# A change to a kernel

A Trainium2 kernel in Tile for eight cores. Each change is traced through the code before it is run; then its result is given, and at the end why.

## The inputs

From the reference program:

~~~python
D_MODEL = 1024
BATCH = 1
SEQ = 2048
DEPTH = 1
CHUNK = 64
Q_BLOCK = 128
N_MIXERS = 3
D_FF = 4 * D_MODEL
EPS = 1e-6
A_HEADS = 8
A_HEAD_DIM = D_MODEL // (2 * A_HEADS)
A_V_DIM = 2 * A_HEAD_DIM
POOL_WINDOWS = (2, 4, 8, 16)
POOL_GROUP = D_MODEL // len(POOL_WINDOWS)
C_HEADS = 8
C_HEAD_DIM = D_MODEL // C_HEADS
C_KV_HEADS = 2
IDX_HEADS = 8
IDX_DIM = 64
TOPK_MAX = 256
C_SPLIT_SIZES = (C_HEADS * C_HEAD_DIM, C_KV_HEADS * C_HEAD_DIM, C_KV_HEADS * C_HEAD_DIM,
                 IDX_HEADS * IDX_DIM, IDX_DIM, IDX_HEADS)
C_IN = sum(C_SPLIT_SIZES)
kernel_name = "hybrid_diffattn_pool_dsa_trunk"
_drawn_inputs = setup_float32
def setup_float32(seed: int = 0) -> dict:
    key = jax.random.key(0)
    ks = jax.random.split(key, 24)
    f32 = jnp.float32
    nA, nB, nC = _n_layers_of(0), _n_layers_of(1), _n_layers_of(2)
    def w(k, shape, fan_in, gain=1.0):
        return jax.random.normal(k, shape, f32) * (gain * fan_in ** -0.5)
    def g(k, shape):
        return 1.0 + 0.02 * jax.random.normal(k, shape, f32)
    def lam(k, shape):
        return 0.1 * jax.random.normal(k, shape, f32)
    return {
        "x": jax.random.normal(ks[0], (BATCH, SEQ, D_MODEL), f32),
        "norm1_g": g(ks[1], (DEPTH, D_MODEL)),
        "norm2_g": g(ks[2], (DEPTH, D_MODEL)),
        "a_w_in": w(ks[3], (nA, D_MODEL, 3 * D_MODEL), D_MODEL),
        "a_q_norm_g": g(ks[4], (nA, A_HEAD_DIM)),
        "a_k_norm_g": g(ks[5], (nA, A_HEAD_DIM)),
        "a_lambda_q1": lam(ks[6], (nA, A_HEAD_DIM)),
        "a_lambda_k1": lam(ks[7], (nA, A_HEAD_DIM)),
        "a_lambda_q2": lam(ks[8], (nA, A_HEAD_DIM)),
        "a_lambda_k2": lam(ks[9], (nA, A_HEAD_DIM)),
        "a_subln_g": g(ks[10], (nA, A_V_DIM)),
        "a_w_out": w(ks[11], (nA, A_HEADS * A_V_DIM, D_MODEL), A_HEADS * A_V_DIM, 0.5),
        "b_w_group": w(ks[12], (nB, len(POOL_WINDOWS), POOL_GROUP, POOL_GROUP), POOL_GROUP),
        "b_scale": g(ks[13], (nB, D_MODEL)),
        "c_w_in": w(ks[14], (nC, D_MODEL, C_IN), D_MODEL),
        "c_q_norm_g": g(ks[15], (nC, C_HEAD_DIM)),
        "c_k_norm_g": g(ks[16], (nC, C_HEAD_DIM)),
        "c_w_out": w(ks[17], (nC, C_HEADS * C_HEAD_DIM, D_MODEL), C_HEADS * C_HEAD_DIM, 0.5),
        "mlp_w1": w(ks[18], (DEPTH, D_MODEL, D_FF), D_MODEL),
        "mlp_w2": w(ks[19], (DEPTH, D_FF, D_MODEL), D_FF, 0.5),
    }
def setup_float32(seed=0):
    import zlib
    import numpy as np
    out = dict(_drawn_inputs(seed))
    spreads = {}
    factors = {'norm1_g': 3.651,
     'norm2_g': 4.854,
     'a_q_norm_g': 7.743,
     'a_k_norm_g': 6.673,
     'a_lambda_q1': 5.427,
     'a_lambda_k2': 8.0,
     'a_subln_g': 6.43}
    for name, (base, spread) in spreads.items():
        noise = np.random.default_rng([zlib.crc32(name.encode()), seed]).standard_normal(out[name].shape)
        drawn = base * np.exp(spread * noise) if base else spread * noise
        out[name] = __import__('jax').numpy.asarray(drawn.astype(out[name].dtype))
    for name, factor in factors.items():
        out[name] = (out[name] * factor).astype(out[name].dtype)
    return out
def setup_inputs():
    return {k: jnp.asarray(v).astype(jnp.bfloat16) for k, v in setup_float32(0).items()}
~~~

## The kernel

This version passes the check below.

~~~python
from contextlib import ExitStack
import concourse.bass as bass
import concourse.tile as tile
from concourse import mybir
from concourse.kernels.custom_comms.mesh import (
    tile_mesh_allgather_device,
    tile_mesh_alltoall_device,
)
from concourse.masks import make_identity
F32 = mybir.dt.float32
BF = mybir.dt.bfloat16
FH = mybir.dt.float16
AF = mybir.ActivationFunctionType
OP = mybir.AluOpType
AX = mybir.AxisListType
GROUPS = [list(range(8))]
EPS = 1e-6
NEG = -1.0e30
BOUND = 32.0
BOUND_BITS = 0x42000000
PBUFS = 16
def input_shard_spec():
    return {}
def slow_attention(nc, sp, psS, psA, psT, qkv, ident, gqk, gsub, epsc, cvec, slow):
    qT = sp.tile([128, 2048], FH, name="qT_s")
    kT = sp.tile([128, 2048], FH, name="kT_s")
    v = sp.tile([128, 16, 128], BF, name="v_s")
    maskL = sp.tile([128, 128], BF, name="maskL")
    maskR = sp.tile([128, 128], BF, name="maskR")
    nc.vector.memset(maskL[:], 0.0)
    nc.vector.memset(maskR[:], 0.0)
    for r in (0, 64):
        nc.vector.memset(maskL[r : r + 1, 0:64], 1.0)
        nc.vector.memset(maskR[r : r + 1, 64:128], NEG)
    for c in range(4):
        qkv(c, sp, psA, psT, qT, kT, v, gqk)
    for i in range(16):
        W = (i + 1) * 128
        nch = (W + 511) // 512
        S = [sp.tile([128, 2048], F32, name="S", bufs=2) for m in range(2)]
        cm = sp.tile([128, 2, 4], F32, name="cm")
        for c in range(nch):
            w = min(512, W - c * 512)
            last = c == nch - 1
            ps = psS.tile([128, 2, 512], F32, name="s")
            for m in range(2):
                r = slice(m * 64, m * 64 + 64)
                nc.tensor.matmul(
                    ps[:, m, 0:w], lhsT=qT[r, i * 128 : (i + 1) * 128], rhs=kT[r, c * 512 : c * 512 + w],
                    start=True, stop=True, skip_group_check=True,
                )
            if last:
                for m in range(2):
                    r = slice(m * 64, m * 64 + 64)
                    nc.tensor.matmul(
                        ps[:, m, w - 128 : w], lhsT=maskL[r, :], rhs=maskR[r, :], start=False, stop=True,
                        skip_group_check=True,
                    )
            for m in range(2):
                nc.vector.tensor_scalar(
                    out=S[m][:, c * 512 : c * 512 + w], in0=ps[:, m, 0:w], scalar1=1.0, scalar2=-3.0e38,
                    op0=OP.mult, op1=OP.max, accum_out=cm[:, m, c : c + 1],
                )
        nm = sp.tile([128, 2], F32, name="nm")
        nc.vector.tensor_reduce(out=nm[:], in_=cm[:, :, 0:nch], op=OP.max, axis=AX.X, negate=True)
        P = [sp.tile([128, 2048], BF, name="P_s", bufs=2) for m in range(2)]
        l = sp.tile([128, 2], F32, name="l")
        for m in range(2):
            nc.scalar.activation(
                out=P[m][:, 0:W], in_=S[m][:, 0:W], func=AF.Exp, bias=nm[:, m : m + 1], scale=1.0,
                accum_out=l[:, m : m + 1],
            )
        rr = sp.tile([128, 2], F32, name="rr")
        nc.vector.reciprocal(out=rr[:], in_=l[:])
        nc.vector.tensor_tensor(out=rr[:], in0=rr[:], in1=cvec[:], op=OP.mult)
        dg = sp.tile([128, 2, 128], BF, name="dg")
        for m in range(2):
            nc.vector.tensor_scalar(
                out=dg[:, m, :], in0=ident[:], scalar1=rr[:, m : m + 1], scalar2=None, op0=OP.mult
            )
        po = psA.tile([128, 512], F32, name="acc")
        for c in range(nch):
            nk = min(4, i + 1 - c * 4)
            pt = psT.tile([128, 4, 128], F32, name="pt")
            for j in range(nk):
                for m in range(2):
                    nc.tensor.matmul(
                        pt[:, j, :], lhsT=P[m][:, (c * 4 + j) * 128 : (c * 4 + j + 1) * 128], rhs=dg[:, m, :],
                        start=m == 0, stop=m == 1,
                    )
            pd = sp.tile([128, 4, 128], BF, name="pd")
            nc.scalar.copy(out=pd[:, 0:nk, :], in_=pt[:, 0:nk, :])
            for j in range(nk):
                nc.tensor.matmul(
                    po[:, 0:128], lhsT=pd[:, j, :], rhs=v[:, c * 4 + j, :],
                    start=c == 0 and j == 0, stop=c * 4 + j == i,
                )
        junk = sp.tile([128, 128], BF, name="junk")
        os_ = sp.tile([128, 4], F32, name="os")
        nc.scalar.activation(out=junk[:], in_=po[:, 0:128], func=AF.Square, accum_out=os_[:, 0:1])
        nc.scalar.activation(out=os_[:, 1:2], in_=os_[:, 0:1], func=AF.Ln, scale=1.0 / 128, bias=epsc[:])
        nc.scalar.activation(out=os_[:, 2:3], in_=os_[:, 1:2], func=AF.Exp, scale=-0.5)
        on = sp.tile([128, 128], BF, name="on_s")
        nc.vector.tensor_scalar(out=on[:], in0=po[:, 0:128], scalar1=os_[:, 2:3], scalar2=None, op0=OP.mult)
        pot = psT.tile([128, 128], BF, name="pt")
        nc.tensor.transpose(pot[:], on[:], ident[:])
        nc.vector.tensor_scalar(out=slow[:, i, :], in0=pot[:], scalar1=gsub[:], scalar2=None, op0=OP.mult)
def kernel(tc, ins, outs):
    nc = tc.nc
    x = ins["x"][0]
    w_in = ins["a_w_in"][0].rearrange("(t p) f -> p t f", p=128)
    w_out = ins["a_w_out"][0].rearrange("(t p) f -> p t f", p=128)
    w1d = ins["mlp_w1"][0].rearrange("(t p) f -> p t f", p=128)
    w2d = ins["mlp_w2"][0].rearrange("(t p) f -> p t f", p=128)
    out = outs[0][0]
    es = ExitStack()
    pid = nc.scalar.partition_id()
    with es:
        cp = es.enter_context(tc.sbuf_pool(name="const", bufs=1))
        wp = es.enter_context(tc.sbuf_pool(name="wts", bufs=1))
        qes = ExitStack()
        qp = qes.enter_context(tc.sbuf_pool(name="qkv", bufs=1))
        nc.scalar.preload_act_table_set("natural_log_exp_and_others")
        xT = qp.tile([128, 8, 2048], BF, name="xT")
        for a, b in ((0, 256), (256, 512), (512, 1024), (1024, 1536), (1536, 2048)):
            nc.sync.dma_start_transpose(out=xT[:, :, a:b], in_=x[a:b, :])
        g1 = cp.tile([128, 8], BF, name="g1")
        nc.scalar.dma_start(out=g1[:], in_=ins["norm1_g"][0].rearrange("(t p) -> p t", p=128))
        gr = cp.tile([128, 2, 64], BF, name="gr")
        nc.scalar.dma_start(out=gr[:, 0, :], in_=ins["a_q_norm_g"][0].partition_broadcast(128))
        nc.scalar.dma_start(out=gr[:, 1, :], in_=ins["a_k_norm_g"][0].partition_broadcast(128))
        wq = qp.tile([128, 8, 512], BF, name="xsq", bufs=1)
        ws = qp.tile([128, 8, 384], FH, name="ws")
        for j in range(3):
            nc.scalar.dma_start(
                out=wq[:, :, j * 128 : (j + 1) * 128],
                in_=w_in[:, :, bass.ds(pid * 128 + j * 1024, 128)],
            )
        gq = cp.tile([128, 1], BF, name="gq")
        gk = cp.tile([128, 1], BF, name="gk")
        for half in range(2):
            sl = slice(half * 64, half * 64 + 64)
            nc.gpsimd.dma_start(out=gq[sl, :], in_=ins["a_q_norm_g"].rearrange("o p -> p o"))
            nc.gpsimd.dma_start(out=gk[sl, :], in_=ins["a_k_norm_g"].rearrange("o p -> p o"))
        gs = cp.tile([128, 1], BF, name="gs")
        nc.gpsimd.dma_start(out=gs[:], in_=ins["a_subln_g"].rearrange("o p -> p o"))
        lq = cp.tile([128, 4, 64], BF, name="lq")
        for j, n in enumerate(("a_lambda_q1", "a_lambda_k1", "a_lambda_q2", "a_lambda_k2")):
            nc.gpsimd.dma_start(out=lq[:, j, :], in_=ins[n][0].partition_broadcast(128))
        g2 = cp.tile([128, 1024], BF, name="g2")
        nc.sync.dma_start(out=g2[:], in_=ins["norm2_g"][0].partition_broadcast(128))
        xres = cp.tile([128, 2, 1024], BF, name="xres")
        for p in range(2):
            nc.scalar.dma_start(
                out=xres[:, p, :], in_=x[bass.ds(pid * 128 + p * 1024, 128), :]
            )
        ident = cp.tile([128, 128], BF, name="ident")
        make_identity(nc, ident[:])
        identh = cp.tile([128, 128], FH, name="identh")
        nc.vector.tensor_copy(out=identh[:], in_=ident[:])
        ones = cp.tile([128, 1], BF, name="ones")
        nc.vector.memset(ones[:], 1.0)
        epsc = cp.tile([128, 1], F32, name="epsc")
        nc.vector.memset(epsc[:], EPS)
        gp = cp.tile([128, 64], F32, name="gp")
        nc.vector.tensor_tensor(out=gp[:], in0=gr[:, 0, :], in1=gr[:, 1, :], op=OP.mult)
        bnd = cp.tile([128, 6], F32, name="bnd")
        nc.vector.tensor_reduce(out=bnd[:, 0:1], in_=gp[:], op=OP.max, axis=AX.X)
        nc.vector.tensor_reduce(out=bnd[:, 1:2], in_=gp[:], op=OP.min, axis=AX.X)
        nc.vector.scalar_tensor_tensor(
            out=bnd[:, 2:3], in0=bnd[:, 1:2], scalar=-1.0, in1=bnd[:, 0:1], op0=OP.mult, op1=OP.max
        )
        nc.vector.tensor_scalar(out=bnd[:, 2:3], in0=bnd[:, 2:3], scalar1=8.0, scalar2=None, op0=OP.mult)
        rv = nc.values_load(bnd[0:1, 2:3].bitcast(mybir.dt.int32), skip_runtime_bounds_check_because="only compared")
        safe = cp.tile([128, 1], F32, name="safe")
        nc.vector.tensor_scalar(out=safe[:], in0=bnd[:, 2:3], scalar1=BOUND, scalar2=None, op0=OP.is_le)
        nbound = cp.tile([128, 1], F32, name="nbound")
        nc.vector.scalar_tensor_tensor(
            out=nbound[:], in0=bnd[:, 2:3], scalar=-1.0, in1=safe[:], op0=OP.mult, op1=OP.mult
        )
        slow = cp.tile([128, 16, 128], BF, name="slow")
        nc.gpsimd.memset(slow[:], 0.0)
        gqk = cp.tile([128, 1], F32, name="gqk")
        nc.vector.tensor_tensor(out=gqk[:], in0=gq[:], in1=gk[:], op=OP.mult)
        nc.vector.tensor_scalar(out=gqk[:], in0=gqk[:], scalar1=0.125, scalar2=None, op0=OP.mult)
        gqks = cp.tile([128, 1], F32, name="gqks")
        nc.vector.tensor_tensor(out=gqks[:], in0=gqk[:], in1=safe[:], op=OP.mult)
        gsub = cp.tile([128, 1], F32, name="gsub")
        nc.vector.tensor_scalar(out=gsub[:], in0=gs[:], scalar1=0.8, scalar2=None, op0=OP.mult)
        gsubs = cp.tile([128, 1], F32, name="gsubs")
        nc.vector.tensor_tensor(out=gsubs[:], in0=gsub[:], in1=safe[:], op=OP.mult)
        lprod = cp.tile([128, 2, 64], F32, name="lprod")
        lsum = cp.tile([128, 2], F32, name="lsum")
        lqv = lq[:].rearrange("p (a b) d -> p a b d", b=2)
        nc.vector.tensor_tensor(out=lprod[:], in0=lqv[:, :, 0, :], in1=lqv[:, :, 1, :], op=OP.mult)
        nc.vector.tensor_reduce(out=lsum[:], in_=lprod[:], op=OP.add, axis=AX.X)
        lexp = cp.tile([128, 2], F32, name="lexp")
        nc.scalar.activation(out=lexp[:], in_=lsum[:], func=AF.Exp)
        cvec = cp.tile([128, 2], F32, name="cvec")
        nc.vector.memset(cvec[:], 1.0)
        nc.vector.scalar_tensor_tensor(
            out=cvec[:, 1:2], in0=lexp[:, 1:2], scalar=-0.2, in1=lexp[:, 0:1],
            op0=OP.add, op1=OP.subtract,
        )
        g1f = cp.tile([128, 8], F32, name="g1f")
        nc.vector.tensor_copy(out=g1f[:], in_=g1[:])
        for t in range(8):
            nc.vector.tensor_scalar(
                out=ws[:, t, :], in0=wq[:, t, 0:384], scalar1=g1f[:, t : t + 1], scalar2=None, op0=OP.mult
            )
        def qkv(c, sb, psA, psT, qT, kT, v, qscale):
            xsq = sb.tile([128, 8, 512], BF, name="xsq", bufs=1)
            xc = xT[:, :, c * 512 : (c + 1) * 512]
            nc.gpsimd.tensor_tensor(out=xsq[:, 0:2, :], in0=xc[:, 0:2, :], in1=xc[:, 0:2, :], op=OP.mult)
            nc.vector.tensor_tensor(out=xsq[:, 2:8, :], in0=xc[:, 2:8, :], in1=xc[:, 2:8, :], op=OP.mult)
            nc.vector.tensor_tensor(out=xsq[:, 4:8, :], in0=xsq[:, 4:8, :], in1=xsq[:, 0:4, :], op=OP.add)
            nc.vector.tensor_tensor(out=xsq[:, 6:8, :], in0=xsq[:, 6:8, :], in1=xsq[:, 4:6, :], op=OP.add)
            raw = sb.tile([128, 4, 384], F32, name="raw", bufs=2)
            ssq = sb.tile([128, 4, 4], F32, name="ssq", bufs=2)
            for t in range(4):
                i = c * 4 + t
                ps = psA.tile([128, 512], F32, name="acc")
                for d in range(8):
                    nc.tensor.matmul(
                        ps[:, 0:384], lhsT=xT[:, d, i * 128 : (i + 1) * 128], rhs=ws[:, d, :],
                        start=d == 0, stop=d == 7,
                    )
                nc.scalar.copy(out=raw[:, t, :], in_=ps[:, 0:384])
                sq = sb.tile([128, 256], BF, name="sq", bufs=2)
                nc.scalar.activation(out=sq[:], in_=ps[:, 0:256], func=AF.Square)
                nc.vector.tensor_reduce(
                    out=ssq[:, t, :], in_=sq[:].rearrange("p (a b) -> p a b", b=64), op=OP.add, axis=AX.X
                )
            px = psT.tile([128, 512], F32, name="pt")
            for t in range(4):
                for d in range(2):
                    nc.tensor.matmul(
                        px[:, t : t + 1], lhsT=xsq[:, 6 + d, t * 128 : (t + 1) * 128], rhs=ones[:],
                        start=d == 0, stop=d == 1,
                    )
            st = sb.tile([128, 4, 5], F32, name="st", bufs=2)
            nc.vector.tensor_scalar(
                out=st[:, :, 4], in0=px[:, 0:4], scalar1=1.0 / 1024, scalar2=EPS, op0=OP.mult, op1=OP.add
            )
            em = sb.tile([128, 4, 1], F32, name="em", bufs=2)
            nc.vector.tensor_scalar(out=em[:], in0=st[:, :, 4:5], scalar1=EPS, scalar2=None, op0=OP.mult)
            nc.vector.scalar_tensor_tensor(
                out=st[:, :, 0:4], in0=ssq[:], scalar=1.0 / 64, in1=em[:].broadcast_to([128, 4, 4]),
                op0=OP.mult, op1=OP.add,
            )
            lnst = sb.tile([128, 20], F32, name="lnst", bufs=2)
            rs = sb.tile([128, 4, 5], F32, name="rs", bufs=2)
            nc.scalar.activation(out=lnst[:], in_=st[:].rearrange("p a b -> p (a b)"), func=AF.Ln)
            nc.scalar.activation(out=rs[:].rearrange("p a b -> p (a b)"), in_=lnst[:], func=AF.Exp, scale=-0.5)
            pq = psT.tile([128, 2, 512], FH, name="pt")
            for t in range(4):
                i = c * 4 + t
                qk = sb.tile([128, 4, 64], FH, name="qk", bufs=2)
                nc.vector.tensor_tensor(
                    out=qk[:], in0=raw[:, t, 0:256].rearrange("p (a b) -> p a b", b=64),
                    in1=rs[:, t, 0:4].unsqueeze(2).broadcast_to([128, 4, 64]), op=OP.mult,
                )
                nc.gpsimd.tensor_scalar(
                    out=v[:, i, 0:128], in0=raw[:, t, 256:384], scalar1=rs[:, t, 4:5], scalar2=None, op0=OP.mult
                )
                qkf = qk[:].rearrange("p a b -> p (a b)")
                nc.tensor.transpose(pq[:, 0, t * 128 : (t + 1) * 128], qkf[:, 0:128], identh[:])
                nc.tensor.transpose(pq[:, 1, t * 128 : (t + 1) * 128], qkf[:, 128:256], identh[:])
            nc.vector.tensor_scalar(
                out=qT[:, c * 512 : (c + 1) * 512], in0=pq[:, 0, :], scalar1=qscale[:], scalar2=None, op0=OP.mult
            )
            nc.vector.tensor_copy(out=kT[:, c * 512 : (c + 1) * 512], in_=pq[:, 1, :])
        with tc.If(rv > BOUND_BITS):
            with ExitStack() as ss:
                sp = ss.enter_context(tc.sbuf_pool(name="slow1", bufs=1, side="right"))
                psS = ss.enter_context(tc.psum_pool(name="slowS", bufs=2))
                psA = ss.enter_context(tc.psum_pool(name="slowA", bufs=2))
                psT = ss.enter_context(tc.psum_pool(name="slowT", bufs=2))
                slow_attention(nc, sp, psS, psA, psT, qkv, ident, gqk, gsub, epsc, cvec, slow)
        at = qes.enter_context(tc.sbuf_pool(name="attn1", bufs=1, side="right"))
        psS = es.enter_context(tc.psum_pool(name="psS", bufs=2))
        psA = es.enter_context(tc.psum_pool(name="psA", bufs=2))
        psT = es.enter_context(tc.psum_pool(name="psT", bufs=2))
        qT = at.tile([128, 2048], FH, name="qT")
        kT = at.tile([128, 2048], FH, name="kT")
        vx = at.tile([128, 16, 132], BF, name="vx")
        nc.gpsimd.memset(vx[:, :, 128:129], 1.0)
        stages = [at.tile([128, 8, 128], BF, name=f"stage{p}") for p in range(2)]
        recv = [cp.tile([128, 8, 128], BF, name=f"recv{p}") for p in range(2)]
        P = {}
        def scores(g):
            for j in range(4 * g + 4):
                off = max(0, j - 4 * g) * 128
                ps = psS.tile([128, 2, 512], F32, name="s")
                for m in range(2):
                    r = slice(m * 64, m * 64 + 64)
                    nc.tensor.matmul(
                        ps[:, m, off:512], lhsT=kT[r, j * 128 : (j + 1) * 128],
                        rhs=qT[r, g * 512 + off : (g + 1) * 512],
                        start=True, stop=True, skip_group_check=True,
                    )
                pt = at.tile([128, 2, 512], BF, name="P", bufs=PBUFS)
                nc.scalar.activation(
                    out=pt[:, :, off:512], in_=ps[:, :, off:512], func=AF.Exp, bias=nbound[:], scale=1.0
                )
                if j >= 4 * g:
                    nc.vector.memset(pt[64:128, :, off : off + 64], 0.0)
                P[g, j] = pt
        def values(g):
            o = at.tile([128, 4, 128], F32, name="o", bufs=2)
            for t in range(4):
                i = 4 * g + t
                po = psA.tile([128, 512], F32, name="acc")
                for m in range(2):
                    for j in range(i + 1):
                        nc.tensor.matmul(
                            po[:, m * 132 : m * 132 + 129], lhsT=P[g, j][:, m, t * 128 : (t + 1) * 128],
                            rhs=vx[:, j, 0:129], start=j == 0, stop=j == i,
                        )
                pv = po[:, 0:264].rearrange("p (a b) -> p a b", b=132)
                rl = at.tile([128, 2], F32, name="rl", bufs=2)
                nc.vector.reciprocal(out=rl[:], in_=pv[:, :, 128])
                o1 = at.tile([128, 128], F32, name="o1", bufs=2)
                nc.vector.tensor_scalar(
                    out=o1[:], in0=pv[:, 1, 0:128], scalar1=rl[:, 1:2], scalar2=cvec[:, 1:2],
                    op0=OP.mult, op1=OP.mult,
                )
                nc.vector.scalar_tensor_tensor(
                    out=o[:, t, :], in0=pv[:, 0, 0:128], scalar=rl[:, 0:1], in1=o1[:], op0=OP.mult, op1=OP.add
                )
            osq = at.tile([128, 4, 128], F32, name="osq", bufs=1)
            nc.gpsimd.tensor_tensor(out=osq[:], in0=o[:], in1=o[:], op=OP.mult)
            ost = at.tile([128, 3, 4], F32, name="ost", bufs=2)
            nc.vector.tensor_reduce(out=ost[:, 0, :], in_=osq[:], op=OP.add, axis=AX.X)
            nc.scalar.activation(out=ost[:, 1, :], in_=ost[:, 0, :], func=AF.Ln, scale=1.0 / 128, bias=epsc[:])
            nc.scalar.activation(out=ost[:, 2, :], in_=ost[:, 1, :], func=AF.Exp, scale=-0.5)
            on = at.tile([128, 4, 128], BF, name="on", bufs=2)
            nc.vector.tensor_tensor(
                out=on[:], in0=o[:], in1=ost[:, 2, :].unsqueeze(2).broadcast_to([128, 4, 128]), op=OP.mult
            )
            pot = psT.tile([128, 4, 128], BF, name="pt")
            for t in range(4):
                nc.tensor.transpose(pot[:, t, :], on[:, t, :], ident[:])
            t0 = g % 2 * 4
            nc.vector.scalar_tensor_tensor(
                out=stages[g // 2][:, t0 : t0 + 4, :], in0=pot[:], scalar=gsubs[:],
                in1=slow[:, 4 * g : 4 * g + 4, :], op0=OP.mult, op1=OP.add,
            )
        wo = wp.tile([128, 8, 1024], BF, name="wo")
        w1 = [wp.tile([128, 8, 2048], BF, name="w1a"), None]
        chain = []
        def load(out, in_):
            d = nc.sync.dma_start(out=out, in_=in_)
            if len(chain) >= 2:
                tc.add_manual_dep(
                    d.ins, chain[-2].ins.name,
                    mybir.DependencyInfo(mybir.DependencyClass.Sync, mybir.DependencyReason.DATA),
                    reason="few weight loads in flight",
                )
            chain.append(d)
        for j in range(4):
            load(wo[:, j * 2 : j * 2 + 2, :], w_out[:, j * 2 : j * 2 + 2, :])
        for j in range(8):
            load(w1[0][:, j, :], w1d[:, j, 0:2048])
        def qkv_(c):
            qkv(c, qp, psA, psT, qT, kT, vx, gqks)
        qkv_(0)
        scores(0)
        qkv_(1)
        scores(1)
        values(0)
        qkv_(2)
        values(1)
        tile_mesh_alltoall_device(tc, recv[0][:], stages[0][:], replica_groups=GROUPS)
        scores(2)
        qkv_(3)
        scores(3)
        values(2)
        values(3)
        tile_mesh_alltoall_device(tc, recv[1][:], stages[1][:], replica_groups=GROUPS)
        qes.close()
        wp2 = es.enter_context(tc.sbuf_pool(name="wts2", bufs=1, reuse_waits="tile"))
        mp = es.enter_context(tc.sbuf_pool(name="mlp", bufs=1, side="right", reuse_waits="tile"))
        w1[1] = wp2.tile([128, 8, 2048], BF, name="w1b")
        w2 = [wp2.tile([128, 16, 1024], BF, name="w2a"), mp.tile([128, 16, 1024], BF, name="w2b")]
        for j in range(8):
            load(w1[1][:, j, :], w1d[:, j, 2048:4096])
        for j in range(16):
            load(w2[j // 8][:, j % 8 * 2 : j % 8 * 2 + 2, :], w2d[:, j * 2 : j * 2 + 2, :])
        uT = [mp.tile([128, 8, 128], BF, name=f"uT{p}") for p in range(2)]
        hs = [mp.tile([128, 1024], F32, name=f"hs{p}") for p in range(2)]
        def outproj(p):
            h = hs[p]
            for c in range(2):
                py = psA.tile([128, 512], F32, name="acc")
                for t in range(8):
                    nc.tensor.matmul(
                        py[:], lhsT=recv[p][:, t, :], rhs=wo[:, t, c * 512 : (c + 1) * 512],
                        start=t == 0, stop=t == 7,
                    )
                nc.vector.tensor_tensor(
                    out=h[:, c * 512 : (c + 1) * 512], in0=py[:], in1=xres[:, p, c * 512 : (c + 1) * 512], op=OP.add
                )
            u = mp.tile([128, 1024], BF, name="u", bufs=2)
            hst = mp.tile([128, 4], F32, name="hst", bufs=2)
            nc.scalar.activation(out=u[:], in_=h[:], func=AF.Square, accum_out=hst[:, 0:1])
            nc.scalar.activation(out=hst[:, 1:2], in_=hst[:, 0:1], func=AF.Ln, scale=1.0 / 1024, bias=epsc[:])
            nc.scalar.activation(out=hst[:, 2:3], in_=hst[:, 1:2], func=AF.Exp, scale=-0.5)
            nc.vector.scalar_tensor_tensor(
                out=u[:], in0=h[:], scalar=hst[:, 2:3], in1=g2[:], op0=OP.mult, op1=OP.mult
            )
            pu = psT.tile([128, 8, 128], BF, name="pt")
            for t in range(8):
                nc.tensor.transpose(pu[:, t, :], u[:, t * 128 : (t + 1) * 128], ident[:])
            nc.vector.tensor_copy(out=uT[p][:], in_=pu[:])
        def mlp1(p):
            hT = mp.tile([128, 32, 128], BF, name="hT", bufs=2)
            for f in range(4):
                ph = psS.tile([128, 2, 512], F32, name="s")
                phv = ph[:].rearrange("p a (b c) -> p (a b) c", c=128)
                for j in range(8):
                    ff = f * 8 + j
                    for t in range(8):
                        nc.tensor.matmul(
                            phv[:, j, :], lhsT=w1[ff // 16][:, t, ff % 16 * 128 : (ff % 16 + 1) * 128],
                            rhs=uT[p][:, t, :], start=t == 0, stop=t == 7,
                        )
                rl2 = mp.tile([128, 8, 128], BF, name="rl2", bufs=2)
                nc.scalar.activation(out=rl2[:], in_=phv, func=AF.Relu)
                nc.vector.tensor_tensor(out=hT[:, f * 8 : f * 8 + 8, :], in0=rl2[:], in1=rl2[:], op=OP.mult)
            return hT
        def mlp2(p, hT):
            for c in range(2):
                py = psA.tile([128, 512], F32, name="acc")
                for ff in range(32):
                    nc.tensor.matmul(
                        py[:], lhsT=hT[:, ff, :], rhs=w2[ff // 16][:, ff % 16, c * 512 : (c + 1) * 512],
                        start=ff == 0, stop=ff == 31,
                    )
                ot = mp.tile([128, 512], BF, name="ot", bufs=2)
                nc.vector.tensor_tensor(out=ot[:], in0=py[:], in1=hs[p][:, c * 512 : (c + 1) * 512], op=OP.add)
                every = mp.tile([128, 8, 512], BF, name="every", bufs=1)
                tile_mesh_allgather_device(
                    tc, every[:], ot[:], "R p f -> S p R f", replica_groups=GROUPS
                )
                nc.sync.dma_start(
                    out=out[p * 1024 : (p + 1) * 1024, c * 512 : (c + 1) * 512].rearrange(
                        "(r p) f -> p r f", p=128
                    ),
                    in_=every[:],
                )
        outproj(0)
        hT0 = mlp1(0)
        outproj(1)
        mlp2(0, hT0)
        mlp2(1, mlp1(1))
~~~

## The check

Each version is built for the chip and then run in the instruction-level simulator with its race detector on. The run must end, and the outputs must be finite and agree with the reference within bounds. A version can fail by a data race, a semaphore race, a deadlock, NaN or inf, wrong values, a read of memory that it has not written, or a refusal by the build. The simulator fills memory that was never written with NaN and refuses most reads of bytes that still belong to an earlier tile. Tile gives a tile its slot at its first write; tiles of one tag take their slots in the order in which the code first writes them, while other ready work may be reordered; a deadlock over slots is found when the kernel is built.

## Change 1, to the kernel above

~~~diff
--- before.py
+++ after.py
@@ -16,95 +16,9 @@
 GROUPS = [list(range(8))]
 EPS = 1e-6
 NEG = -1.0e30
-BOUND = 32.0
-BOUND_BITS = 0x42000000
-PBUFS = 16
+PBUFS = 18
 def input_shard_spec():
     return {}
-def slow_attention(nc, sp, psS, psA, psT, qkv, ident, gqk, gsub, epsc, cvec, slow):
-    qT = sp.tile([128, 2048], FH, name="qT_s")
-    kT = sp.tile([128, 2048], FH, name="kT_s")
-    v = sp.tile([128, 16, 128], BF, name="v_s")
-    maskL = sp.tile([128, 128], BF, name="maskL")
-    maskR = sp.tile([128, 128], BF, name="maskR")
-    nc.vector.memset(maskL[:], 0.0)
-    nc.vector.memset(maskR[:], 0.0)
-    for r in (0, 64):
-        nc.vector.memset(maskL[r : r + 1, 0:64], 1.0)
-        nc.vector.memset(maskR[r : r + 1, 64:128], NEG)
-    for c in range(4):
-        qkv(c, sp, psA, psT, qT, kT, v, gqk)
-    for i in range(16):
-        W = (i + 1) * 128
-        nch = (W + 511) // 512
-        S = [sp.tile([128, 2048], F32, name="S", bufs=2) for m in range(2)]
-        cm = sp.tile([128, 2, 4], F32, name="cm")
-        for c in range(nch):
-            w = min(512, W - c * 512)
-            last = c == nch - 1
-            ps = psS.tile([128, 2, 512], F32, name="s")
-            for m in range(2):
-                r = slice(m * 64, m * 64 + 64)
-                nc.tensor.matmul(
-                    ps[:, m, 0:w], lhsT=qT[r, i * 128 : (i + 1) * 128], rhs=kT[r, c * 512 : c * 512 + w],
-                    start=True, stop=True, skip_group_check=True,
-                )
-            if last:
-                for m in range(2):
-                    r = slice(m * 64, m * 64 + 64)
-                    nc.tensor.matmul(
-                        ps[:, m, w - 128 : w], lhsT=maskL[r, :], rhs=maskR[r, :], start=False, stop=True,
-                        skip_group_check=True,
-                    )
-            for m in range(2):
-                nc.vector.tensor_scalar(
-                    out=S[m][:, c * 512 : c * 512 + w], in0=ps[:, m, 0:w], scalar1=1.0, scalar2=-3.0e38,
-                    op0=OP.mult, op1=OP.max, accum_out=cm[:, m, c : c + 1],
-                )
-        nm = sp.tile([128, 2], F32, name="nm")
-        nc.vector.tensor_reduce(out=nm[:], in_=cm[:, :, 0:nch], op=OP.max, axis=AX.X, negate=True)
-        P = [sp.tile([128, 2048], BF, name="P_s", bufs=2) for m in range(2)]
-        l = sp.tile([128, 2], F32, name="l")
-        for m in range(2):
-            nc.scalar.activation(
-                out=P[m][:, 0:W], in_=S[m][:, 0:W], func=AF.Exp, bias=nm[:, m : m + 1], scale=1.0,
-                accum_out=l[:, m : m + 1],
-            )
-        rr = sp.tile([128, 2], F32, name="rr")
-        nc.vector.reciprocal(out=rr[:], in_=l[:])
-        nc.vector.tensor_tensor(out=rr[:], in0=rr[:], in1=cvec[:], op=OP.mult)
-        dg = sp.tile([128, 2, 128], BF, name="dg")
-        for m in range(2):
-            nc.vector.tensor_scalar(
-                out=dg[:, m, :], in0=ident[:], scalar1=rr[:, m : m + 1], scalar2=None, op0=OP.mult
-            )
-        po = psA.tile([128, 512], F32, name="acc")
-        for c in range(nch):
-            nk = min(4, i + 1 - c * 4)
-            pt = psT.tile([128, 4, 128], F32, name="pt")
-            for j in range(nk):
-                for m in range(2):
-                    nc.tensor.matmul(
-                        pt[:, j, :], lhsT=P[m][:, (c * 4 + j) * 128 : (c * 4 + j + 1) * 128], rhs=dg[:, m, :],
-                        start=m == 0, stop=m == 1,
-                    )
-            pd = sp.tile([128, 4, 128], BF, name="pd")
-            nc.scalar.copy(out=pd[:, 0:nk, :], in_=pt[:, 0:nk, :])
-            for j in range(nk):
-                nc.tensor.matmul(
-                    po[:, 0:128], lhsT=pd[:, j, :], rhs=v[:, c * 4 + j, :],
-                    start=c == 0 and j == 0, stop=c * 4 + j == i,
-                )
-        junk = sp.tile([128, 128], BF, name="junk")
-        os_ = sp.tile([128, 4], F32, name="os")
-        nc.scalar.activation(out=junk[:], in_=po[:, 0:128], func=AF.Square, accum_out=os_[:, 0:1])
-        nc.scalar.activation(out=os_[:, 1:2], in_=os_[:, 0:1], func=AF.Ln, scale=1.0 / 128, bias=epsc[:])
-        nc.scalar.activation(out=os_[:, 2:3], in_=os_[:, 1:2], func=AF.Exp, scale=-0.5)
-        on = sp.tile([128, 128], BF, name="on_s")
-        nc.vector.tensor_scalar(out=on[:], in0=po[:, 0:128], scalar1=os_[:, 2:3], scalar2=None, op0=OP.mult)
-        pot = psT.tile([128, 128], BF, name="pt")
-        nc.tensor.transpose(pot[:], on[:], ident[:])
-        nc.vector.tensor_scalar(out=slow[:, i, :], in0=pot[:], scalar1=gsub[:], scalar2=None, op0=OP.mult)
 def kernel(tc, ins, outs):
     nc = tc.nc
     x = ins["x"][0]
@@ -126,9 +40,6 @@
             nc.sync.dma_start_transpose(out=xT[:, :, a:b], in_=x[a:b, :])
         g1 = cp.tile([128, 8], BF, name="g1")
         nc.scalar.dma_start(out=g1[:], in_=ins["norm1_g"][0].rearrange("(t p) -> p t", p=128))
-        gr = cp.tile([128, 2, 64], BF, name="gr")
-        nc.scalar.dma_start(out=gr[:, 0, :], in_=ins["a_q_norm_g"][0].partition_broadcast(128))
-        nc.scalar.dma_start(out=gr[:, 1, :], in_=ins["a_k_norm_g"][0].partition_broadcast(128))
         wq = qp.tile([128, 8, 512], BF, name="xsq", bufs=1)
         ws = qp.tile([128, 8, 384], FH, name="ws")
         for j in range(3):
@@ -160,35 +71,23 @@
         nc.vector.tensor_copy(out=identh[:], in_=ident[:])
         ones = cp.tile([128, 1], BF, name="ones")
         nc.vector.memset(ones[:], 1.0)
+        maskL = cp.tile([128, 128], BF, name="maskL")
+        maskR = cp.tile([128, 128], BF, name="maskR")
+        sel = cp.tile([128, 128], BF, name="sel")
+        nc.gpsimd.memset(maskL[:], 0.0)
+        nc.gpsimd.memset(maskR[:], 0.0)
+        nc.gpsimd.memset(sel[:], 0.0)
+        for r in (0, 64):
+            nc.gpsimd.memset(maskL[r : r + 1, 0:64], 1.0)
+            nc.gpsimd.memset(maskR[r : r + 1, 64:128], NEG)
+            nc.gpsimd.memset(sel[r : r + 1, :], 1.0)
         epsc = cp.tile([128, 1], F32, name="epsc")
         nc.vector.memset(epsc[:], EPS)
-        gp = cp.tile([128, 64], F32, name="gp")
-        nc.vector.tensor_tensor(out=gp[:], in0=gr[:, 0, :], in1=gr[:, 1, :], op=OP.mult)
-        bnd = cp.tile([128, 6], F32, name="bnd")
-        nc.vector.tensor_reduce(out=bnd[:, 0:1], in_=gp[:], op=OP.max, axis=AX.X)
-        nc.vector.tensor_reduce(out=bnd[:, 1:2], in_=gp[:], op=OP.min, axis=AX.X)
-        nc.vector.scalar_tensor_tensor(
-            out=bnd[:, 2:3], in0=bnd[:, 1:2], scalar=-1.0, in1=bnd[:, 0:1], op0=OP.mult, op1=OP.max
-        )
-        nc.vector.tensor_scalar(out=bnd[:, 2:3], in0=bnd[:, 2:3], scalar1=8.0, scalar2=None, op0=OP.mult)
-        rv = nc.values_load(bnd[0:1, 2:3].bitcast(mybir.dt.int32), skip_runtime_bounds_check_because="only compared")
-        safe = cp.tile([128, 1], F32, name="safe")
-        nc.vector.tensor_scalar(out=safe[:], in0=bnd[:, 2:3], scalar1=BOUND, scalar2=None, op0=OP.is_le)
-        nbound = cp.tile([128, 1], F32, name="nbound")
-        nc.vector.scalar_tensor_tensor(
-            out=nbound[:], in0=bnd[:, 2:3], scalar=-1.0, in1=safe[:], op0=OP.mult, op1=OP.mult
-        )
-        slow = cp.tile([128, 16, 128], BF, name="slow")
-        nc.gpsimd.memset(slow[:], 0.0)
         gqk = cp.tile([128, 1], F32, name="gqk")
         nc.vector.tensor_tensor(out=gqk[:], in0=gq[:], in1=gk[:], op=OP.mult)
         nc.vector.tensor_scalar(out=gqk[:], in0=gqk[:], scalar1=0.125, scalar2=None, op0=OP.mult)
-        gqks = cp.tile([128, 1], F32, name="gqks")
-        nc.vector.tensor_tensor(out=gqks[:], in0=gqk[:], in1=safe[:], op=OP.mult)
         gsub = cp.tile([128, 1], F32, name="gsub")
         nc.vector.tensor_scalar(out=gsub[:], in0=gs[:], scalar1=0.8, scalar2=None, op0=OP.mult)
-        gsubs = cp.tile([128, 1], F32, name="gsubs")
-        nc.vector.tensor_tensor(out=gsubs[:], in0=gsub[:], in1=safe[:], op=OP.mult)
         lprod = cp.tile([128, 2, 64], F32, name="lprod")
         lsum = cp.tile([128, 2], F32, name="lsum")
         lqv = lq[:].rearrange("p (a b) d -> p a b d", b=2)
@@ -208,15 +107,24 @@
             nc.vector.tensor_scalar(
                 out=ws[:, t, :], in0=wq[:, t, 0:384], scalar1=g1f[:, t : t + 1], scalar2=None, op0=OP.mult
             )
-        def qkv(c, sb, psA, psT, qT, kT, v, qscale):
-            xsq = sb.tile([128, 8, 512], BF, name="xsq", bufs=1)
+        at = qes.enter_context(tc.sbuf_pool(name="attn1", bufs=1, side="right"))
+        pes = ExitStack()
+        psM = pes.enter_context(tc.psum_pool(name="psM", bufs=2))
+        psS = pes.enter_context(tc.psum_pool(name="psS", bufs=2))
+        psA = pes.enter_context(tc.psum_pool(name="psA", bufs=2))
+        qT = at.tile([128, 2048], FH, name="qT")
+        kT = at.tile([128, 2048], FH, name="kT")
+        vx = at.tile([128, 16, 132], BF, name="vx")
+        nc.gpsimd.memset(vx[:, :, 128:129], 1.0)
+        def qkv(c):
+            xsq = qp.tile([128, 8, 512], BF, name="xsq", bufs=1)
             xc = xT[:, :, c * 512 : (c + 1) * 512]
-            nc.gpsimd.tensor_tensor(out=xsq[:, 0:2, :], in0=xc[:, 0:2, :], in1=xc[:, 0:2, :], op=OP.mult)
-            nc.vector.tensor_tensor(out=xsq[:, 2:8, :], in0=xc[:, 2:8, :], in1=xc[:, 2:8, :], op=OP.mult)
+            nc.gpsimd.tensor_tensor(out=xsq[:, 0:3, :], in0=xc[:, 0:3, :], in1=xc[:, 0:3, :], op=OP.mult)
+            nc.vector.tensor_tensor(out=xsq[:, 3:8, :], in0=xc[:, 3:8, :], in1=xc[:, 3:8, :], op=OP.mult)
             nc.vector.tensor_tensor(out=xsq[:, 4:8, :], in0=xsq[:, 4:8, :], in1=xsq[:, 0:4, :], op=OP.add)
             nc.vector.tensor_tensor(out=xsq[:, 6:8, :], in0=xsq[:, 6:8, :], in1=xsq[:, 4:6, :], op=OP.add)
-            raw = sb.tile([128, 4, 384], F32, name="raw", bufs=2)
-            ssq = sb.tile([128, 4, 4], F32, name="ssq", bufs=2)
+            raw = qp.tile([128, 4, 384], F32, name="raw", bufs=2)
+            ssq = qp.tile([128, 4, 4], F32, name="ssq", bufs=2)
             for t in range(4):
                 i = c * 4 + t
                 ps = psA.tile([128, 512], F32, name="acc")
@@ -226,69 +134,89 @@
                         start=d == 0, stop=d == 7,
                     )
                 nc.scalar.copy(out=raw[:, t, :], in_=ps[:, 0:384])
-                sq = sb.tile([128, 256], BF, name="sq", bufs=2)
+                sq = qp.tile([128, 256], BF, name="sq", bufs=2)
                 nc.scalar.activation(out=sq[:], in_=ps[:, 0:256], func=AF.Square)
                 nc.vector.tensor_reduce(
                     out=ssq[:, t, :], in_=sq[:].rearrange("p (a b) -> p a b", b=64), op=OP.add, axis=AX.X
                 )
-            px = psT.tile([128, 512], F32, name="pt")
+            px = psA.tile([128, 512], F32, name="acc")
             for t in range(4):
                 for d in range(2):
                     nc.tensor.matmul(
                         px[:, t : t + 1], lhsT=xsq[:, 6 + d, t * 128 : (t + 1) * 128], rhs=ones[:],
                         start=d == 0, stop=d == 1,
                     )
-            st = sb.tile([128, 4, 5], F32, name="st", bufs=2)
+            st = qp.tile([128, 4, 5], F32, name="st", bufs=2)
             nc.vector.tensor_scalar(
                 out=st[:, :, 4], in0=px[:, 0:4], scalar1=1.0 / 1024, scalar2=EPS, op0=OP.mult, op1=OP.add
             )
-            em = sb.tile([128, 4, 1], F32, name="em", bufs=2)
+            em = qp.tile([128, 4, 1], F32, name="em", bufs=2)
             nc.vector.tensor_scalar(out=em[:], in0=st[:, :, 4:5], scalar1=EPS, scalar2=None, op0=OP.mult)
             nc.vector.scalar_tensor_tensor(
                 out=st[:, :, 0:4], in0=ssq[:], scalar=1.0 / 64, in1=em[:].broadcast_to([128, 4, 4]),
                 op0=OP.mult, op1=OP.add,
             )
-            lnst = sb.tile([128, 20], F32, name="lnst", bufs=2)
-            rs = sb.tile([128, 4, 5], F32, name="rs", bufs=2)
+            lnst = qp.tile([128, 20], F32, name="lnst", bufs=2)
+            rs = qp.tile([128, 4, 5], F32, name="rs", bufs=2)
             nc.scalar.activation(out=lnst[:], in_=st[:].rearrange("p a b -> p (a b)"), func=AF.Ln)
             nc.scalar.activation(out=rs[:].rearrange("p a b -> p (a b)"), in_=lnst[:], func=AF.Exp, scale=-0.5)
-            pq = psT.tile([128, 2, 512], FH, name="pt")
+            pq = psA.tile([128, 2, 512], FH, name="acc")
             for t in range(4):
                 i = c * 4 + t
-                qk = sb.tile([128, 4, 64], FH, name="qk", bufs=2)
+                qk = qp.tile([128, 4, 64], FH, name="qk", bufs=2)
                 nc.vector.tensor_tensor(
                     out=qk[:], in0=raw[:, t, 0:256].rearrange("p (a b) -> p a b", b=64),
                     in1=rs[:, t, 0:4].unsqueeze(2).broadcast_to([128, 4, 64]), op=OP.mult,
                 )
                 nc.gpsimd.tensor_scalar(
-                    out=v[:, i, 0:128], in0=raw[:, t, 256:384], scalar1=rs[:, t, 4:5], scalar2=None, op0=OP.mult
+                    out=vx[:, i, 0:128], in0=raw[:, t, 256:384], scalar1=rs[:, t, 4:5], scalar2=None, op0=OP.mult
                 )
                 qkf = qk[:].rearrange("p a b -> p (a b)")
                 nc.tensor.transpose(pq[:, 0, t * 128 : (t + 1) * 128], qkf[:, 0:128], identh[:])
                 nc.tensor.transpose(pq[:, 1, t * 128 : (t + 1) * 128], qkf[:, 128:256], identh[:])
             nc.vector.tensor_scalar(
-                out=qT[:, c * 512 : (c + 1) * 512], in0=pq[:, 0, :], scalar1=qscale[:], scalar2=None, op0=OP.mult
+                out=qT[:, c * 512 : (c + 1) * 512], in0=pq[:, 0, :], scalar1=gqk[:], scalar2=None, op0=OP.mult
             )
             nc.vector.tensor_copy(out=kT[:, c * 512 : (c + 1) * 512], in_=pq[:, 1, :])
-        with tc.If(rv > BOUND_BITS):
-            with ExitStack() as ss:
-                sp = ss.enter_context(tc.sbuf_pool(name="slow1", bufs=1, side="right"))
-                psS = ss.enter_context(tc.psum_pool(name="slowS", bufs=2))
-                psA = ss.enter_context(tc.psum_pool(name="slowA", bufs=2))
-                psT = ss.enter_context(tc.psum_pool(name="slowT", bufs=2))
-                slow_attention(nc, sp, psS, psA, psT, qkv, ident, gqk, gsub, epsc, cvec, slow)
-        at = qes.enter_context(tc.sbuf_pool(name="attn1", bufs=1, side="right"))
-        psS = es.enter_context(tc.psum_pool(name="psS", bufs=2))
-        psA = es.enter_context(tc.psum_pool(name="psA", bufs=2))
-        psT = es.enter_context(tc.psum_pool(name="psT", bufs=2))
-        qT = at.tile([128, 2048], FH, name="qT")
-        kT = at.tile([128, 2048], FH, name="kT")
-        vx = at.tile([128, 16, 132], BF, name="vx")
-        nc.gpsimd.memset(vx[:, :, 128:129], 1.0)
         stages = [at.tile([128, 8, 128], BF, name=f"stage{p}") for p in range(2)]
         recv = [cp.tile([128, 8, 128], BF, name=f"recv{p}") for p in range(2)]
         P = {}
+        mT = {}
+        def maxes(g):
+            nq = at.tile([128, 4, 128], BF, name="nq", bufs=2)
+            nc.gpsimd.memset(nq[:], 0.0)
+            for t in range(4):
+                i = 4 * g + t
+                W = (i + 1) * 128
+                nch = (W + 511) // 512
+                cm = at.tile([128, 2, 4], F32, name="cm", bufs=2)
+                for c in range(nch):
+                    w = min(512, W - c * 512)
+                    ps = [psM.tile([128, 512], F32, name="mx") for m in range(2)]
+                    for m in range(2):
+                        r = slice(m * 64, m * 64 + 64)
+                        nc.tensor.matmul(
+                            ps[m][:, 0:w], lhsT=qT[r, i * 128 : (i + 1) * 128], rhs=kT[r, c * 512 : c * 512 + w],
+                            start=True, stop=True, skip_group_check=True,
+                        )
+                    if c == nch - 1:
+                        for m in range(2):
+                            r = slice(m * 64, m * 64 + 64)
+                            nc.tensor.matmul(
+                                ps[m][:, w - 128 : w], lhsT=maskL[r, :], rhs=maskR[r, :], start=False, stop=True,
+                                skip_group_check=True,
+                            )
+                    for m in range(2):
+                        nc.vector.tensor_reduce(out=cm[:, m, c : c + 1], in_=ps[m][:, 0:w], op=OP.max, axis=AX.X)
+                nqv = nq[:, t, :].rearrange("p (a b) -> p a b", b=64)[:, :, 0]
+                nc.vector.tensor_reduce(out=nqv, in_=cm[:, :, 0:nch], op=OP.max, axis=AX.X, negate=True)
+            pm = psA.tile([128, 4, 128], BF, name="acc")
+            for t in range(4):
+                nc.tensor.transpose(pm[:, t, :], nq[:, t, :], ident[:])
+            mT[g] = at.tile([128, 4, 128], BF, name="mT", bufs=2)
+            nc.scalar.copy(out=mT[g][:], in_=pm[:])
         def scores(g):
+            mr = mT[g][:].rearrange("p a b -> p (a b)")
             for j in range(4 * g + 4):
                 off = max(0, j - 4 * g) * 128
                 ps = psS.tile([128, 2, 512], F32, name="s")
@@ -297,14 +225,23 @@
                     nc.tensor.matmul(
                         ps[:, m, off:512], lhsT=kT[r, j * 128 : (j + 1) * 128],
                         rhs=qT[r, g * 512 + off : (g + 1) * 512],
-                        start=True, stop=True, skip_group_check=True,
-                    )
+                        start=True, stop=False, skip_group_check=True,
+                    )
+                for m in range(2):
+                    r = slice(m * 64, m * 64 + 64)
+                    nc.tensor.matmul(
+                        ps[:, m, off:512], lhsT=sel[r, :], rhs=mr[r, off:512],
+                        start=False, stop=True, skip_group_check=True,
+                    )
+                if j >= 4 * g:
+                    for m in range(2):
+                        r = slice(m * 64, m * 64 + 64)
+                        nc.tensor.matmul(
+                            ps[:, m, off : off + 128], lhsT=maskR[r, :], rhs=maskL[r, :],
+                            start=False, stop=True, skip_group_check=True,
+                        )
                 pt = at.tile([128, 2, 512], BF, name="P", bufs=PBUFS)
-                nc.scalar.activation(
-                    out=pt[:, :, off:512], in_=ps[:, :, off:512], func=AF.Exp, bias=nbound[:], scale=1.0
-                )
-                if j >= 4 * g:
-                    nc.vector.memset(pt[64:128, :, off : off + 64], 0.0)
+                nc.scalar.activation(out=pt[:, :, off:512], in_=ps[:, :, off:512], func=AF.Exp)
                 P[g, j] = pt
         def values(g):
             o = at.tile([128, 4, 128], F32, name="o", bufs=2)
@@ -338,13 +275,12 @@
             nc.vector.tensor_tensor(
                 out=on[:], in0=o[:], in1=ost[:, 2, :].unsqueeze(2).broadcast_to([128, 4, 128]), op=OP.mult
             )
-            pot = psT.tile([128, 4, 128], BF, name="pt")
+            pot = psA.tile([128, 4, 128], BF, name="acc")
             for t in range(4):
                 nc.tensor.transpose(pot[:, t, :], on[:, t, :], ident[:])
             t0 = g % 2 * 4
-            nc.vector.scalar_tensor_tensor(
-                out=stages[g // 2][:, t0 : t0 + 4, :], in0=pot[:], scalar=gsubs[:],
-                in1=slow[:, 4 * g : 4 * g + 4, :], op0=OP.mult, op1=OP.add,
+            nc.vector.tensor_scalar(
+                out=stages[g // 2][:, t0 : t0 + 4, :], in0=pot[:], scalar1=gsub[:], scalar2=None, op0=OP.mult
             )
         wo = wp.tile([128, 8, 1024], BF, name="wo")
         w1 = [wp.tile([128, 8, 2048], BF, name="w1a"), None]
@@ -362,23 +298,31 @@
             load(wo[:, j * 2 : j * 2 + 2, :], w_out[:, j * 2 : j * 2 + 2, :])
         for j in range(8):
             load(w1[0][:, j, :], w1d[:, j, 0:2048])
-        def qkv_(c):
-            qkv(c, qp, psA, psT, qT, kT, vx, gqks)
-        qkv_(0)
+        def a2a(p):
+            tile_mesh_alltoall_device(tc, recv[p][:], stages[p][:], replica_groups=GROUPS)
+        qkv(0)
+        maxes(0)
+        qkv(1)
         scores(0)
-        qkv_(1)
+        maxes(1)
+        values(0)
+        qkv(2)
         scores(1)
-        values(0)
-        qkv_(2)
+        maxes(2)
         values(1)
-        tile_mesh_alltoall_device(tc, recv[0][:], stages[0][:], replica_groups=GROUPS)
+        qkv(3)
         scores(2)
-        qkv_(3)
+        a2a(0)
+        maxes(3)
+        values(2)
         scores(3)
-        values(2)
         values(3)
-        tile_mesh_alltoall_device(tc, recv[1][:], stages[1][:], replica_groups=GROUPS)
+        a2a(1)
         qes.close()
+        pes.close()
+        psS = es.enter_context(tc.psum_pool(name="psH", bufs=2, reuse_waits="tile"))
+        psA = es.enter_context(tc.psum_pool(name="psY", bufs=2, reuse_waits="tile"))
+        psT = es.enter_context(tc.psum_pool(name="psU", bufs=2, reuse_waits="tile"))
         wp2 = es.enter_context(tc.sbuf_pool(name="wts2", bufs=1, reuse_waits="tile"))
         mp = es.enter_context(tc.sbuf_pool(name="mlp", bufs=1, side="right", reuse_waits="tile"))
         w1[1] = wp2.tile([128, 8, 2048], BF, name="w1b")
~~~

### Trace

1. The diff, hunk by hunk.
 - `BOUND` and `slow_attention` go; `PBUFS` rises from 16 to 18.
 - The `gr` loads, `gp`, `bnd`, `rv`, `safe`, `nbound`, `slow`, `gqks` and `gsubs` go.
 - `maskL`, `maskR` and `sel` appear in `cp`, set on gpsimd.
 - `at` opens earlier, under `qes`, and three PSUM pools (`psM`, `psS`, `psA`) open earlier, under `pes`.
 - `qkv` splits the squares 3/5; `px` and `pq` move to tag `acc`.
 - The `tc.If` goes.
 - `maxes(g)` is new: tags `mx`, `nq`, `cm`, `mT`.
 - `scores` adds max and mask matmuls; the bias and the P memset go.
 - `values` puts `pot` in `acc` and drops `slow`.
 - The call order changes, and PSUM pools `psH`, `psY` and `psU` open after `pes.close()`.

2. Names. Do any removed names survive? `gqk` replaces `qscale` and `gsub` replaces `gsubs`. `gq` and `gk` still come from the gpsimd DMAs. `nbound` no longer appears in `scores`. `psT` is read only by `outproj`, after its new definition. Rebinding `psS` and `psA` follows every call of `qkv`, `scores` and `values`, so those closures use the old pools. The names resolve.

3. PSUM space. `psM` takes 2 × 2 KiB = 2 banks, `psS` 2 × 4 KiB = 4, and `psA` 2 × 2 KiB = 2. The total is 8, exactly full. `pq` is 2 × 512 × 2 bytes = 2 KiB; `pm` and `pot` are 1 KiB. Later `psH` takes 4, `psY` 2 and `psU` 2, where `pu` is 8 × 128 × 2 = 2 KiB. These follow `pes.close()` and ask for tile-wise waits, so their first writes wait for the old tiles. That fits.

4. SBUF. In the attention phase `at` gains 4 KiB of P, 2 of `nq` and 2 of `mT`, while `cp` loses `slow` (4 KiB) and gains 0.75. `at` is about 65 KiB, `qp` about 61, `wp` 48 and `cp` about 13: near 187 KiB. The MLP phase only shrinks. No limit is near.

5. The constants. `nc.gpsimd.memset(maskL[r : r + 1, 0:64], 1.0)` starts at partitions 0 and 64 in SBUF, which gpsimd may write. The full zeroing precedes it; partition 0 belongs to one Q7 core in both writes and 64 to another, and Tile orders the overlap. Every byte of the three tiles is written before a matmul reads it.

6. `maxes(0)`, t=0: W=128, nch=1, w=128. Each m gets its own `mx` tile, hence its own bank. This matters because the Trainium skill's PSUM page says different row tiles must not write one bank at once: rows 0–63 go to one tile and rows 64–127 to the other. The mask matmul hits `ps[m][:, 0:128]`, whose bits the start=True matmul has set, so it adds. `maskL` as lhsT gives NEG at q<64, k≥64. At i=15: W=2048, nch=4, the last w=512 and the mask is on 384:512. At i=4: W=640, the second chunk has w=128 and the mask is on 0:128. `cm[:, :, 0:nch]` is fully written before its read.

7. `nq`: zeroed by gpsimd, then `nqv` picks columns 0 and 64 of `[128,128]`, shape [128,2], matching the reduction of `[128,2,nch]`. Is a bf16 output refused as low-precision accumulation? The op is max with negate, which selects a value and rounds once; nothing is summed in bf16. No printed line shows the builder's test, so a small doubt remains.

8. The transpose puts -max of map m in row 64m of `pm`, zeros elsewhere. BF in and BF out at unit step is legal, and ScalarE may read bf16 PSUM. `mT[g]` reads as `[128,512]` in `mr`, query t*128+q, the same order as `qT[r, g * 512 + off : ...]`.

9. `scores`. The first matmul starts bank m over off:512. The second adds `sel` row 0 or 64 times `mr`, giving -max[q] on all keys. For j=4g+3, off=384 and the mask covers 384:512. With `maskR` as lhsT the result is NEG at k≥64, q<64: the transposed orientation is right. Could one map's start clear the other's bits? Map m occupies its own 2 KiB of the 4 KiB tile, so it clears a different bank. All three writers of one bank use the same row group. The Trainium skill's TensorE page states that matmuls start and complete in program order.

10. Values. Scores come from gains near 7.7 × 6.7, so maxima near 200 or more; rounding the max to bf16 shifts by about 0.5, or 1 above 256. The same shift applies to every key of a query and also to column 128 of `vx`, from which `rl` is formed, so it cancels in the quotient. The exponent stays near at most 1: no inf, and each row keeps at least one P near 1, so no 0 denominator. Masked entries are about -1e30 and give 0, replacing the removed memset. For P reads, j ≤ 4g+t means off ≤ t*128, so nothing unwritten is read.

11. `values` end: `gsub` is still 0.8 × gain, and `slow` was only the alternative result. `cvec` is unchanged, so the difference of the two maps keeps its sign.

12. Slots of `P`: 4, 8, 12 and 16 tiles. `scores(1)` follows `values(0)`; at `scores(3)` `values(2)` already precedes it in the code, so its 12 are releasable. 16 ≤ 18 lets `scores(3)` finish before `values(3)`. No cycle.

13. Slots of `acc`: the order is four `ps`, `px`, `pq` in `qkv`, then `pm`, or four `po` and `pot`. Does any hold its slot while needing a later `acc`? `ps` is released by the `raw` copy and the Square; `px` is released into `st`; `pq` needs only `raw` and `rs`; `po` is released into `o`, and `pot` comes after the fourth. None does. `mT(2)` needs `scores(0)` done, which is earlier in the code. The `mx` pair is released by its two reductions.

14. `qkv` split: gpsimd writes blocks 0–2 and vector 3–7; the add of 0:4 into 4:8 needs both, and Tile tracks it. All inputs are SBUF, so gpsimd is legal.

15. Collectives. `a2a(0)` comes after `values(1)`, which fills `stages[0]` columns 4:8; `a2a(1)` follows `values(3)`. Their mutual order and the later gathers are unchanged. The removed `If` took no needed wait with it, since nothing else reads its tiles.

16. Weighing. No fault was found on a schedule. The riskiest new access is the accumulating `sel` and mask matmuls in `ps`, closed by the start=True matmul over the same off:512 in a separate bank per map. The remaining doubt is the builder's view of the bf16 max reduction and of tile-wise reuse in a PSUM pool. The forecast is a pass.

Verdict before the run: it passes the check (chance of passing: 80 in 100).

### Result

The version passed the check.

## Why change 1 passed

A near version produced NaN or inf:

~~~text
concourse.bass_interp.WorkerFailure: Worker process crashed during simulation: 4 (exit code 1), 6 (exit code 1), 7 (exit code 1)
Worker 4 raised bass_rust.NonfiniteError: dt.float32@s_467_set:[[1024, 128], [1, 1024]]_acted has 1 nonfinite elements, 0.000762939453125%
(The other workers' errors are in this exception's `raised`, and on stderr.)
~~~

From that version to this one:

~~~diff
--- before.py
+++ after.py
@@ -234,8 +234,13 @@
                         start=False, stop=True, skip_group_check=True,
                     )
+                if j >= 4 * g:
+                    for m in range(2):
+                        r = slice(m * 64, m * 64 + 64)
+                        nc.tensor.matmul(
+                            ps[:, m, off : off + 128], lhsT=maskR[r, :], rhs=maskL[r, :],
+                            start=False, stop=True, skip_group_check=True,
+                        )
                 pt = at.tile([128, 2, 512], BF, name="P", bufs=PBUFS)
                 nc.scalar.activation(out=pt[:, :, off:512], in_=ps[:, :, off:512], func=AF.Exp)
-                if j >= 4 * g:
-                    nc.vector.memset(pt[64:128, :, off : off + 64], 0.0)
                 P[g, j] = pt
         def values(g):
~~~

The fragile place is the diagonal block. `maxes` adds `maskL`/`maskR` before `op=OP.max`, so the row maximum that `sel` and `mr` subtract covers permitted keys only. A masked key (key row 64 or above, query column below 64) is not bounded by it. With gain factors 7.743 and 6.673, scores have a spread near 52, so a masked score can exceed that maximum by more than about 88.7, where fp32 exp overflows.

The near version ran `AF.Exp` on such raw differences and cleared them afterwards with `nc.vector.memset(pt[64:128, :, off : off + 64], 0.0)`. The clear would erase the bad value, but the simulator rejects the activation result itself. Its message names fp32 tile `s_467_set`, [128 × 1024], with one nonfinite element: 1/131072 is the printed 0.00076 %. A full tile means off = 0, that is j ≤ 4g, and of those blocks only j = 4g holds masked keys.

Here `lhsT=maskR[r, :], rhs=maskL[r, :]` adds -1e30 before the exponential, giving 0. The deciding rule, finite values on the way, comes from the check and the message.

The starting kernel used the same late memset safely. There `nbound` bounded every key, and above 32 `safe` zeroed both `gqks` and `nbound`.

The trace in hindsight. The forecast was right. Steps 9 and 10 decided it: they check the mask's orientation and conclude that masked entries give 0. Neither says that the subtracted maximum excludes masked keys, so that masking after the exponential would overflow; step 16 calls these matmuls riskiest for accumulation only.

Step 5 is false: "partition 0 belongs to one Q7 core in both writes and 64 to another". Counted from the operand's start, partition 64 is core 4's in the full memset and core 0's in the row memset. "Tile orders the overlap" therefore carries that point, and no printed line shows a wait between these Pool memsets; a simulator pass does not settle it for a chip.

Step 4's "No limit is near" is too strong, because it sums only the attention phase. In the MLP phase `wp` holds 48 KiB, `wp2` 64, `mp` about 78 and `cp` about 13, about 203 KiB per partition, where the Trainium skill's SBUF page gives about 208 usable. The change shrinks that phase, so the build still fits.

The run settles the builder doubts of steps 7 and 16: the bf16 max and the PSUM reuse were accepted.

To carry over. When a softmax changes from a bound over all keys to a maximum over permitted keys, check that masked scores get their large negative term before the exponential; clearing the result afterwards leaves an overflow on the way.
